# A change to a kernel

A Trainium2 kernel in raw Bass. Each change is traced through the code before it is run; then its result is given, and at the end why.

## The inputs

From the reference program:

~~~python
D_MODEL = 1024
BATCH = 1
SEQ = 256
DEPTH = 1
CTX_LEN = 256
GRID_W = 64
D_RNN = 1024
RNN_HEADS = 4
RNN_HEAD_DIM = D_RNN // RNN_HEADS
CONV_W = 4
LRU_C = 8.0
D_POOL = 1024
POOL_WINDOWS = (2, 4, 8, 16)
POOL_GROUP = D_POOL // len(POOL_WINDOWS)
IN_COLS = 2 * D_RNN + D_POOL + 2 * D_MODEL
N_EXPERTS = 32
TOP_K = 4
D_FF = 1024
SWIGLU_LIMIT = 7.0
SWIGLU_ALPHA = 1.702
EPS = 1e-6
kernel_name = 'hybrid_rglru_pool_moe_block'
_drawn_inputs = setup_inputs
def setup_inputs(seed: int = 0) -> dict:
    key = jax.random.key(seed)
    ks = iter(jax.random.split(key, 40))
    f32 = jnp.float32
    L = DEPTH
    def nrm(shape, scale):
        return jax.random.normal(next(ks), shape, f32) * scale
    def gain(shape):
        return 1.0 + 0.05 * jax.random.normal(next(ks), shape, f32)
    u = jax.random.uniform(next(ks), (L, 2, D_RNN), f32, minval=0.9, maxval=0.999)
    a0 = u ** (1.0 / LRU_C)
    lam = jnp.log(a0) - jnp.log1p(-a0)
    return {
        'x': nrm((BATCH, SEQ, D_MODEL), 1.0),
        'c': nrm((BATCH, D_MODEL), 1.0),
        'ctx': nrm((BATCH, CTX_LEN, D_MODEL), 1.0),
        'c_ctx': nrm((D_MODEL,), 1.0),
        'w_mod': nrm((L, D_MODEL, 6 * D_MODEL), 0.5 * D_MODEL ** -0.5),
        'b_mod': nrm((L, 6 * D_MODEL), 0.02),
        'norm_pre_mix': gain((L, D_MODEL)),
        'norm_post_mix': gain((L, D_MODEL)),
        'norm_pre_ffn': gain((L, D_MODEL)),
        'norm_post_ffn': gain((L, D_MODEL)),
        'w_in': nrm((L, D_MODEL, IN_COLS), D_MODEL ** -0.5),
        'conv_w': nrm((L, CONV_W, D_RNN), CONV_W ** -0.5),
        'conv_b': nrm((L, D_RNN), 0.02),
        'lru_wa': nrm((L, 2, RNN_HEADS, RNN_HEAD_DIM, RNN_HEAD_DIM), RNN_HEAD_DIM ** -0.5),
        'lru_ba': nrm((L, 2, D_RNN), 0.02),
        'lru_wx': nrm((L, 2, RNN_HEADS, RNN_HEAD_DIM, RNN_HEAD_DIM), RNN_HEAD_DIM ** -0.5),
        'lru_bx': nrm((L, 2, D_RNN), 0.02),
        'lru_lambda': lam,
        'pool_w': nrm((L, len(POOL_WINDOWS), POOL_GROUP, POOL_GROUP), POOL_GROUP ** -0.5),
        'pool_scale': 1.0 + 0.1 * jax.random.normal(next(ks), (L, D_POOL), f32),
        'w_rnn_proj': nrm((L, D_RNN, D_MODEL), D_RNN ** -0.5),
        'w_pool_proj': nrm((L, D_POOL, D_MODEL), D_POOL ** -0.5),
        'w_out': nrm((L, D_MODEL, D_MODEL), D_MODEL ** -0.5),
        'router_w': nrm((L, D_MODEL, N_EXPERTS), D_MODEL ** -0.5),
        'router_b': nrm((L, N_EXPERTS), 0.01),
        'exp_w1': nrm((L, N_EXPERTS, D_MODEL, 2 * D_FF), D_MODEL ** -0.5),
        'exp_b1': nrm((L, N_EXPERTS, 2 * D_FF), 0.02),
        'exp_w2': nrm((L, N_EXPERTS, D_FF, D_MODEL), D_FF ** -0.5),
        'exp_b2': nrm((L, N_EXPERTS, D_MODEL), 0.02),
    }
def setup_inputs(seed=0):
    import zlib
    import numpy as np
    out = dict(_drawn_inputs(seed))
    spreads = {}
    factors = {'norm_post_ffn': 4.13, 'lru_ba': 8.0, 'lru_bx': 8.0, 'exp_b1': 8.0, 'exp_b2': 8.0}
    for name, (base, spread) in spreads.items():
        noise = np.random.default_rng([zlib.crc32(name.encode()), seed]).standard_normal(out[name].shape)
        drawn = base * np.exp(spread * noise) if base else spread * noise
        out[name] = __import__('jax').numpy.asarray(drawn.astype(out[name].dtype))
    for name, factor in factors.items():
        out[name] = (out[name] * factor).astype(out[name].dtype)
    return out
~~~

## The kernel

This version passes the check below. Parts that the changes do not touch are left out, as marked.

~~~python
from contextlib import ExitStack
import numpy as np
import concourse.bass as bass
from concourse import mybir
F32 = mybir.dt.float32
I32 = mybir.dt.int32
U32 = mybir.dt.uint32
ALU = mybir.AluOpType
ACT = mybir.ActivationFunctionType
AX = mybir.AxisListType
ds = bass.ds
P = 128
D = 1024
KT = D // P
SEQ = 256
CTX = 256
TOK = CTX + SEQ
TT = SEQ // P
# ... lines 19 to 24 left out
E = 32
TOPK = 4
SLOTS = 64
MORE = 16
# ... lines 29 to 32 left out
NP = E + 1
# ... lines 34 to 36 left out
EPS = 1e-6
# ... lines 38 to 40 left out
CW = KT * CHUNK
BANK = 512
HALF = 512
# ... lines 44 to 80 left out
def build(nc, I, out):
    ctx = ExitStack()
    with ctx:
        def sb(name, shape, dt=F32):
            return ctx.enter_context(nc.sbuf_tensor(name, shape, dt))
        def sem(name):
            return ctx.enter_context(nc.semaphore(name))
# ... lines 88 to 94 left out
        RB = sb("RB", [P, 1408])
# ... lines 96 to 98 left out
        psum = [ctx.enter_context(nc.psum_tensor(f"bank{b}", [P, BANK], F32)) for b in range(8)]
        ident = sb("ident", [P, P])
        ones = sb("ones", [P, P])
        upper = sb("upper", [P, P])
# ... lines 103 to 111 left out
        small = sb("small", [P, 160])
# ... lines 113 to 133 left out
        x1 = x1b[:, :].rearrange("p (t d) -> p t d", t=TT)
        vtok = vtokb[:, :].rearrange("p (t d) -> p t d", t=TT)
        mG = temps[:, 2048:4096].rearrange("p (t d) -> p t d", t=TT)
        vT = temps[:, 0:2048].rearrange("p (j t) -> p j t", j=KT)
        scratch = slot(M2, D)
        modrow = temps[:, 0:HALF]
        iotaI = nc.alloc_sbuf_tensor_at("iotaI", [P, 512], I32, offset=RB_at)
        acc = [slot(ACC), slot(ACC + 1)]
        row = {"g1": slot(ROWS_AT, D), "sc2": arena[:, ROWS_AT * CW + D:(ROWS_AT + 1) * CW], "sh2": b2buf[:, :], "g2": g2row[:, :]}
        ACC_ROWS = [("g1", "sh2"), ("sc2", "g2")]
# ... lines 144 to 155 left out
        brow = {g: arena[:, TMP * CW + n * D:TMP * CW + (n + 1) * D] for n, g in enumerate(("g1", "sh2", "sc2", "g2"))}
        nrow = {g: arena[:, TMP * CW + (n + 4) * D:TMP * CW + (n + 5) * D] for n, g in enumerate(("g1", "sc2", "g2"))}
# ... lines 158 to 160 left out
        lg = RB[:, 0:64].rearrange("p (t e) -> p t e", t=TT)
        mx = RB[:, 64:80].rearrange("p (t k) -> p t k", t=TT)
        ixf = RB[:, 80:96].rearrange("p (t k) -> p t k", t=TT)
        ew = RB[:, 96:104].rearrange("p (t k) -> p t k", t=TT)
        mask = RB[:, 128:192].rearrange("p (t e) -> p t e", t=TT)
        oh = RB[:, 192:448].rearrange("p (t k e) -> p t k e", t=TT, k=TOPK)
        ohw = RB[:, 448:704].rearrange("p (t k e) -> p t k e", t=TT, k=TOPK)
        cnt = RB[0:MORE, 704:736]
        ovr = RB[0:MORE, 736:832].rearrange("p (r e) -> p r e", r=3)
        ovs = RB[0:MORE, 832:864]
        inc = RB[0:MORE, 864:896]
        combT = RB[0:E, 896:1152]
        posr = RB[0:MORE, 1152:1248].rearrange("p (r e) -> p r e", r=3)
        exc = RB[0:MORE, 1248:1280]
        look = RB[0:MORE, 192:384].rearrange("p (q n) -> p q n", q=2)
        tabf = RB[0:MORE, 384:386]
        turn = RB[0:MORE, 448:480]
        place = RB[0:MORE, 480:512]
        same = RB[0:MORE, 544:576]
        pick, away, back = (RB[0:MORE, 512 + n:513 + n] for n in range(3))
        ixu = sb("ixu", [P, 16], U32)
        b2s = b2buf[0:E, :]
        rank_v = rank[:, :].rearrange("p (t e) -> p t e", t=TT)
        comb_v = comb[:, :].rearrange("p (t e) -> p t e", t=TT)
        sel = hot[:, 0:128].rearrange("p (t c) -> p t c", t=TT)
        selw = hot[:, 128:384].rearrange("p (t c) -> p t c", t=TT)
        gt = hot[:, 384:640]
        xg = temps[:, 0:512].rearrange("p (h j c) -> p h j c", h=2, j=4)
        xgt = temps[:, 512:1024]
        actT = temps[:, 1024:1536].rearrange("p (h j c) -> p h j c", h=2, j=4)
        yS = temps[:, 1536:2048]
        glu, sg, lin, actf = (temps[:, 2048 + q * HALF:2560 + q * HALF] for q in range(4))
        mout = temps[:, 0:2048].rearrange("p (t d) -> p t d", t=TT)
        wo_w = [slot(n).rearrange("p (k n) -> p k n", k=2) for n in OUT_SLOTS]
        bselq = bsel[:, :].rearrange("p (q c) -> p q c", q=4)
        ring_landed = [sem(f"ring_landed{r}") for r in range(RING)]
        expert_landed = [sem(f"expert_landed{n}") for n in range(WSLOTS)]
        vecs_landed, tokens_landed, late_landed = sem("vecs_landed"), sem("tokens_landed"), sem("late_landed")
        xres_landed, b2_landed = sem("xres_landed"), sem("b2_landed")
        w_used = sem("w_used")
        mod_landed = [sem(f"mod_landed{n}") for n in range(KT)]
        gm_landed = [sem(f"gm_landed{q}") for q in range(4)]
        mod_used, mod_turned, gm_done, uT_act, uT_dve = (
# ... lines 204 to 209 stand in the diff
        actT_done, actT_ready = sem("actT_done"), sem("actT_ready")
        out_written = sem("out_written")
        consts_ready, pads_ready = sem("consts_ready"), sem("pads_ready")
        job_done = sem("job_done")
        read_act, read_dve = sem("read_act"), sem("read_dve")
        ssq_ready, rstd_var, rstd_root, tok_scaled = sem("ssq_ready"), sem("rstd_var"), sem("rstd_root"), sem("tok_scaled")
        silu_th, silu_ready = sem("silu_th"), sem("silu_ready")
        lam_abs, lam_exp, lru_consts = sem("lam_abs"), sem("lam_exp"), sem("lru_consts")
        mod_ready = sem("mod_ready")
        conv_done = sem("conv_done")
        gates_done, gates_read, coef_ready, lru_done = sem("gates_done"), sem("gates_read"), sem("coef_ready"), sem("lru_done")
        gelu_ready, yrnn_ready, pool_ready = sem("gelu_ready"), sem("yrnn_ready"), sem("pool_ready")
        merged_ready = sem("merged_ready")
        ssq2_ready, var2, root2, x1_ready, v_ready, ssq3_ready, var3, root3 = (
            sem(n) for n in ("ssq2_ready", "var2", "root2", "x1_ready", "v_ready", "ssq3_ready", "var3", "root3"))
        neg_max, exps_ready, mask_ready, comb_ready = (
            sem(n) for n in ("neg_max", "exps_ready", "mask_ready", "comb_ready"))
        table_ready, table_done, items_ready = sem("table_ready"), sem("table_done"), sem("items_ready")
        sel_ready, selw_ready, gather_done = sem("sel_ready"), sem("selw_ready"), sem("gather_done")
        glu_ready, sig_ready, act_ready = sem("glu_ready"), sem("sig_ready"), sem("act_ready")
        spread_done, gt_ready, y_ready, scatter_done = (
            sem(n) for n in ("spread_done", "gt_ready", "y_ready", "scatter_done"))
        ssq4_ready, var4, root4, out_ready = sem("ssq4_ready"), sem("var4"), sem("root4"), sem("out_ready")
        act_warm = sem("act_warm")
        act_chain, dve_chain, pool_chain, tail_chain = sem("act_chain"), sem("dve_chain"), sem("pool_chain"), sem("tail_chain")
        plan = front_plan()
        number, reads = {}, {"A": 0, "V": 0}
        read_at = []
        for kind, n, reader in plan:
            if kind == "lru":
                continue
            number[kind, n] = len(read_at)
            reads[reader] += 1
            read_at.append((reader, reads[reader]))
        JOBS = len(read_at)
        TAIL_BANK = {("rk", 0): 6, ("vt", 2): 0, ("vt", 3): 1, ("lg", 1): 7, ("rk", 1): 6}
        BANK_AFTER = {("rk", 0): ("vt", 1), ("lg", 1): ("lg", 0), ("rk", 1): ("rk", 0)}
        def bank_of(kind, n):
            return psum[TAIL_BANK.get((kind, n), 4 + number[kind, n] % 4)]
        def read_of(kind, n):
            reader, count = read_at[number[kind, n]]
            return (read_act if reader == "A" else read_dve), count
# ... lines 252 to 318 left out
        def _(sp):
            def load_expert(q, e, c):
                s = (q * CPI + c) % WSLOTS
                sp.dma_start(wslot[s], expert_src(e, c)).then_inc(expert_landed[s], 16)
            load_vectors(sp, (ROWS1 + ROWS2)[0::2])
            for k in range(KT):
                sp.dma_start(slot(MOD_SLOTS[k]), w_mod[k * P:(k + 1) * P, 0:CW]).then_inc(mod_landed[k], 16)
            for n, parts in enumerate(chunks):
                if n >= RING:
                    sp.wait_ge(*chunk_used(n - RING))
                else:
                    sp.wait_ge(mod_used, n + 1)
                at = RING_SLOTS[n % RING] * CW
                for src, o in parts:
# ... lines 333 to 338 left out
                    sp.dma_start(dst, src).then_inc(ring_landed[n % RING], 16)
                if n == chunk_no["mr", 3]:
                    sp.wait_ge(lru_done, 2 * HEADS)
                    for g, c in (("g1", 2), ("sh2", 3), ("sc2", 4), ("g2", 5)):
                        sp.dma_start(brow[g], xrows(I["b_mod"][0:1, c * D:(c + 1) * D])).then_inc(brow_landed, 16)
                    for g, name in (("g1", "norm_post_mix"), ("sc2", "norm_pre_ffn"), ("g2", "norm_post_ffn")):
                        sp.dma_start(nrow[g], xrows(I[name])).then_inc(brow_landed, 16)
                if n == chunk_no["pp", 2]:
                    sp.wait_ge(job_done, number["mp", 3] + 1)
                    load_expert(0, 0, 0)
                    load_expert(0, 0, 1)
                if n == chunk_no["pp", 3]:
                    sp.wait_ge(job_done, number["pw", 3] + 1)
                    load_expert(0, 0, 2)
                    load_expert(0, 0, 3)
                if n == chunk_no["rp", 0]:
                    sp.wait_ge(job_done, number["rs", 7] + 1)
                    for c in range(4):
                        sp.dma_start(wo_w[c], I["w_out"][0, c * 256:(c + 1) * 256, :].rearrange(
                            "(k p) n -> p k n", p=P)).then_inc(wo_landed, 16)
            sp.wait_ge(rows_ready, 1)
            for c in range(4, 8):
                load_expert(0, 0, c)
            for c in range(RING):
                sp.wait_ge(*chunk_used(NF - RING + c))
                load_expert(0, 0, 8 + c)
            sp.dma_start(x1, I["x"][0].rearrange("(t p) d -> p t d", p=P)).then_inc(xres_landed, 16)
            sp.wait_ge(wo_done, 2 * TT)
            for c in range(4):
                load_expert(1, 1, c)
            sp.wait_ge(ssq3_ready, TT)
            load_expert(1, 1, 4)
            sp.wait_ge(v_ready, TT)
            sp.dma_start(b2s, I["exp_b2"][0]).then_inc(b2_landed, 16)
            load_expert(1, 1, 5)
            for q in range(1, E - 1):
                if q == FETCHED:
                    sp.wait_ge(items_ready, 1)
                e = q if q < FETCHED else sp.value_load(tabE[0:1, q + (q > TWICE):q + (q > TWICE) + 1], min_val=0, max_val=E - 1)
                for c in range(CPI):
                    n = q * CPI + c - WSLOTS
                    if n >= 0:
                        sp.wait_ge(w_used, place_done(n // CPI) * CPI + n % CPI + 1)
                        load_expert(q, e, c)
            last_item = sp.value_load(more[0:1, 0:1], min_val=0, max_val=MORE - 1) + (NP - 1)
            with sp.Fori(NP - 1, last_item + 1) as i:
                e = sp.value_load(tabE[0:1, ds(i, 1)], min_val=0, max_val=E - 1)
                for c in range(CPI):
# ... lines 387 to 395 stand in the diff
            chain = [0]
            def link(ins):
                chain[0] += 1
                ins.then_inc(pool_chain, 1)
                pool.wait_ge(pool_chain, chain[0])
            pool.dma_start(xin[:, 0:2, :], I["ctx"][0].rearrange("(t p) d -> p t d", p=P)).then_inc(tokens_landed, 16)
            pool.dma_start(xin[:, 2:4, :], I["x"][0].rearrange("(t p) d -> p t d", p=P)).then_inc(tokens_landed, 16)
            g.memset(ident[:, :], 0.0)
            g.memset(upper[:, :], 1.0)
            g.memset(sT[:, :], 0.0)
            link(g.memset(ones[:, :], 1.0))
            g.affine_select(out=ident[:, :], in_=ident[:, :], compare_op=ALU.not_equal, fill=1.0, base=0,
                            pattern=[[-1, P]], channel_multiplier=1)
            g.affine_select(out=upper[:, :], in_=upper[:, :], compare_op=ALU.is_gt, fill=0.0, base=0,
# ... lines 410 to 431 left out
            unit = ident[:, :].rearrange("p (q e) -> p e q", q=4)
            def bias_rows_of(e):
                one = unit[:, ds(e, 1), :].rearrange("p a q -> p q a").broadcast_to([P, 4, SLOTS])
# ... lines 435 to 444 left out
            last_item = pool.value_load(more[0:1, 0:1], min_val=0, max_val=MORE - 1) + (NP - 1)
            with pool.Fori(FIXED, last_item) as i:
# ... lines 447 to 449 left out
        def _(pe):
            mm = nc.tensor.matmul
            job = [0]
            def start_job(kind, n):
# ... lines 454 to 460 left out
                if m >= 4:
                    reader, count = read_at[m - 4]
                    pe.wait_ge(read_act if reader == "A" else read_dve, count)
                return psum[4 + m % 4]
            def end_job(ins):
                job[0] += 1
                ins.then_inc(job_done, 1)
# ... lines 468 to 491 left out
            def bank_read(b):
                pe.wait_ge(*read_of(*max((key for key in number if bank_of(*key) is psum[b]), key=lambda key: number[key])))
# ... lines 494 to 504 left out
            for kind, n, _ in plan:
# ... lines 506 to 534 left out
                elif kind == "xt":
                    for t in range(4):
                        last = nc.tensor.transpose(b[:, t * P:(t + 1) * P], xin[:, t, n * P:(n + 1) * P], ident[:, :])
                    end_job(last)
                elif kind == "xr":
                    w = arrive("xr", n - n % 2).rearrange("p (k n) -> p k n", k=KT)
                    j = n % 2
                    for k in range(KT):
                        if n == 0:
                            pe.wait_ge(uT_act if k % 2 else uT_dve, k // 2 + 1)
                        last = mm(b[:, :], w[:, k, j * P:(j + 1) * P], uT[:, k, :], start=(k == 0), stop=(k == KT - 1))
                    end_job(last)
                elif kind in ("xp", "gg", "mr", "mp", "rp", "pp"):
                    if kind == "rp" and n == 0:
                        pe.wait_ge(yrnn_ready, 1)
                    if kind == "pp" and n == 0:
                        pe.wait_ge(read_act, read_at[number["pw", 3]][1])
                    w = arrive(kind, n).rearrange("p (k n) -> p k n", k=KT)
                    src = {"rp": gT, "pp": ypT}.get(kind, uT[:, :, CTX:TOK])
                    for j in range(2):
                        for k in range(KT):
                            last = mm(b[:, j * SEQ:(j + 1) * SEQ], w[:, k, j * P:(j + 1) * P], src[:, k, :],
                                      start=(k == 0), stop=(k == KT - 1))
                    end_job(last)
                elif kind == "pw":
# ... lines 560 to 563 left out
                    for j in range(2):
                        for k in range(2):
                            last = mm(b[:, j * SEQ:(j + 1) * SEQ], w[:, n, k, j * P:(j + 1) * P],
                                      xpp[:, n, k * ROWS:(k + 1) * ROWS, PAD:PAD + ROW], start=(k == 0), stop=(k == 1))
                    end_job(last)
                elif kind == "rs":
                    pe.wait_ge(gm_done, 16)
                    end_job(mm(b[:, :], ones[:, :], acc[n // 4][:, n % 4 * HALF:(n % 4 + 1) * HALF], start=True, stop=True))
                elif kind == "vt":
# ... lines 573 to 581 left out
                    if n == 2:
                        first_bias()
                        fill(psum[0], FILL[0])
                    pe.wait_ge(v_ready, t + 1)
                    for j in range(4):
                        k = 4 * q + j
                        last = nc.tensor.transpose(b[:, j * P:(j + 1) * P], vtok[:, t, k * P:(k + 1) * P], ident[:, :])
                    end_job(last)
                elif kind == "lg":
# ... lines 591 to 595 left out
                    pe.wait_ge(read_act, read_at[number["vt", 2 * n]][1])
                    pe.wait_ge(read_dve, read_at[number["vt", 2 * n + 1]][1])
                    for k in range(KT):
                        last = mm(b[:, 0:E], vT[:, k, n * P:(n + 1) * P], rw[:, k * E:(k + 1) * E],
                                  start=(k == 0), stop=(k == KT - 1))
                    end_job(last)
                elif kind == "rk" and n == 0:
                    wo(1, 1, 6, KT)
                    pe.wait_ge(mask_ready, 1)
                    end_job(mm(b[:, 0:E], upper[:, :], mask[:, 0, :], start=True, stop=True))
                elif kind == "rk":
# ... lines 607 to 615 stand in the diff
                for t in range(TT):
                    last = nc.tensor.transpose(psum[0][0:E, t * P:(t + 1) * P], comb_v[:, t, :], ident[:, :])
# ... lines 618 to 626 stand in the diff
                pe.wait_ge(xgt_ready, n + 1)
                b = psum[1] if isinstance(n, int) and n == 0 else psum[4]
                for j in range(4):
                    last = nc.tensor.transpose(b[:, j * P:(j + 1) * P], xgt[:, j * P:(j + 1) * P], ident[:, :])
                last.then_inc(xT_done, 1)
            def first_map(i):
                for k in range(KT):
                    s = slot_of(i, k)
                    pe.wait_ge(expert_landed[s], landed_at(i, k))
                    for q in range(2):
                        for h in range(2):
                            last = mm(psum[4 + q][h * SLOTS:(h + 1) * SLOTS, :], xg[:, k // 4, k % 4, :],
                                      wslot[s][:, q, h * HALF:(h + 1) * HALF], start=False, stop=(k == KT - 1))
                    last.then_inc(w_used, 1)
            def second_map(i):
                for c in range(8, 12):
                    s = slot_of(i, c)
                    pe.wait_ge(expert_landed[s], landed_at(i, c))
                    for kk in range(2):
                        k = 2 * (c % 4) + kk
                        for h in range(2):
                            last = mm(psum[6][h * SLOTS:(h + 1) * SLOTS, :], actT[:, k // 4, k % 4, :],
                                      wslot[s][:, kk, h * HALF:(h + 1) * HALF], start=(k == 0), stop=(k == KT - 1))
                    last.then_inc(w_used, 1)
            def scatter(n):
                pe.wait_ge(gt_ready, n + 1)
                pe.wait_ge(y_ready, n + 1)
                for t in range(TT):
                    for h in range(2):
                        r = slice(h * SLOTS, (h + 1) * SLOTS)
# ... lines 657 to 664 stand in the diff
                        mm(psum[2 * t + half][:, :], combT[:, t * P:(t + 1) * P], b2s[:, half * 512:(half + 1) * 512],
                           start=True, stop=False, skip_group_check=True)
            def item(i, first=False, last=False):
                pe.wait_ge(bsel_ready, i + 1)
                pe.wait_ge(xg_ready, i + 1)
                if not first:
                    pe.wait_ge(gt_ready, i)
# ... lines 672 to 680 stand in the diff
                if first:
                    pe.wait_ge(items_ready, 1)
                for j in range(4):
                    turned = nc.tensor.transpose(psum[7][:, j * P:(j + 1) * P], actf[:, j // 2 * 256 + j % 2:j // 2 * 256 + 256:2], ident[:, :])
                turned.then_inc(actT_done, 1)
                if not last:
                    turn_tokens(i + 1)
                pe.wait_ge(selw_ready, i + 1)
                for t in range(TT):
                    turned = nc.tensor.transpose(psum[5][:, t * P:(t + 1) * P], selw[:, t, :], ident[:, :])
# ... lines 691 to 707 stand in the diff
            last_item = pe.value_load(more[0:1, 0:1], min_val=0, max_val=MORE - 1) + (NP - 1)
            with pe.Fori(FIXED, last_item) as i:
                item(i)
            item(last_item, last=True)
            scatter(last_item)
        @block.scalar
        def _(act):
# ... lines 715 to 717 left out
            def link(ins):
                chain[0] += 1
                ins.then_inc(act_chain, 1)
                act.wait_ge(act_chain, chain[0])
            def job_of(kind, n):
                act.wait_ge(job_done, number[kind, n] + 1)
                return bank_of(kind, n)
            act.wait_ge(read_dve, 1)
            a.activation(small[:, 0:16], vecT[:, 0:16], ACT.Tanh, scale=0.5).then_inc(silu_th, 1)
# ... lines 727 to 729 left out
            for t in range(4):
                ins = a.activation(tmp(6).rearrange("p j t -> p (j t)"), xin[:, t, :], ACT.Square, accum_out=stat[:, t:t + 1])
# ... lines 732 to 734 left out
            a.activation(stat[:, 8:12], stat[:, 4:8], ACT.Sqrt).then_inc(rstd_root, 1)
            for q in range(4):
                act.dma_start(b1r[q * E:(q + 1) * E, :], I["exp_b1"][0][:, q * HALF:(q + 1) * HALF]).then_inc(late_landed, 16)
# ... lines 738 to 740 left out
            for k in range(1, KT, 2):
                b = job_of("xt", k)
                a.activation(uT[:, k, :], b[:, :], ACT.Copy).then_inc(read_act, 1)
            act.wait_ge(mod_ready, 1)
            for k in range(1, KT, 2):
                act.wait_ge(read_act, read_at[number["xt", k]][1])
# ... lines 747 to 753 left out
            def take_xr(j):
# ... lines 755 to 757 left out
                a.activation(xrp[:, j % 2, :, 2:2 + CTX], b[:, :].rearrange("p (s t) -> p s t", s=2),
                             ACT.Copy).then_inc(read_act, 1)
# ... lines 760 to 762 left out
            for s in range(2 * HEADS):
# ... lines 764 to 767 left out
                for j in range(2):
                    c = d * KT + 2 * h + j
                    a.activation(thr[:, j, :], psum[j][:, :], ACT.Tanh, bias=lamw[:, 64 + c:65 + c], scale=0.5)
                    ins = a.activation(thi[:, j, :], psum[2 + j][:, :], ACT.Tanh, bias=lamw[:, 80 + c:81 + c], scale=0.5)
# ... lines 772 to 780 left out
                a.activation(rt, tnh, ACT.Sqrt).then_inc(coef_ready, 1)
                if s < 4:
                    take_xr(s + 4)
                else:
# ... lines 785 to 788 left out
                    ins = a.activation(xpp[:, gi, :, PAD:PAD + ROW], b[:, :].rearrange("p (r q) -> p r q", q=ROW), ACT.Copy)
                    ins.then_inc(read_act, 1)
            for c in range(4):
                b = job_of("gg", c)
                a.activation(x1b[:, c * 512:(c + 1) * 512], b[:, :], ACT.Copy).then_inc(read_act, 1)
            act.wait_ge(read_act, read_at[number["gg", 3]][1])
# ... lines 795 to 801 left out
            for gi in range(4):
                b = job_of("pw", gi)
                for j in range(2):
                    c = COL["pool_scale"] + 2 * gi + j
                    ins = a.activation(ypT[:, 2 * gi + j, :], b[:, j * SEQ:(j + 1) * SEQ], ACT.Copy,
                                       scale=vecT[:, c:c + 1])
                ins.then_inc(read_act, 1)
            for n in range(8):
                b = job_of("rs", n)
                r = row[ACC_ROWS[n // 4][n % 4 // 2]]
                a.activation(r[:, n % 2 * HALF:(n % 2 + 1) * HALF], b[:, :], ACT.Copy).then_inc(read_act, 1)
            a.activation(stat[:, 16:18], ones[:, 0:2], ACT.Sqrt).then_inc(act_warm, 1)
            act.wait_ge(act_warm, 1)
            act.wait_ge(merged_ready, 4)
            def square_mix(t, h):
                act.wait_ge(wo_done, 2 * t + h + 1)
                a.activation(scratch[:, h * HALF:(h + 1) * HALF], psum[2 * t + h][:, :], ACT.Square, scale=0.5,
                             accum_out=small[:, 64 + 2 * t + h:65 + 2 * t + h]).then_inc(ssq2_ready, 1)
                act.wait_ge(ssq2_ready, 2 * t + h + 1)
            def roots(t):
                act.wait_ge(var2, t + 1)
                a.activation(stat[:, 16 + t:17 + t], stat[:, 14 + t:15 + t], ACT.Sqrt).then_inc(root2, 1)
                act.wait_ge(x1_ready, t + 1)
                a.activation(scratch[:, :], x1[:, t, :], ACT.Square,
                             accum_out=stat[:, 20 + t:21 + t]).then_inc(ssq3_ready, 1)
                act.wait_ge(ssq3_ready, t + 1)
                act.wait_ge(var3, t + 1)
                a.activation(stat[:, 24 + t:25 + t], stat[:, 22 + t:23 + t], ACT.Sqrt).then_inc(root3, 1)
            def take_turned(t):
                b = job_of("vt", 2 * t)
                a.activation(vT[:, 0:4, t * P:(t + 1) * P], b[:, :].rearrange("p (j t) -> p j t", j=4),
                             ACT.Copy).then_inc(read_act, 1)
# ... lines 834 to 837 left out
            take_turned(0)
            square_mix(1, 1)
            roots(1)
            take_turned(1)
            for t in range(TT):
                act.wait_ge(neg_max, t + 1)
                a.activation(ew[:, t, :], mx[:, t, 0:TOPK], ACT.Exp, bias=stat[:, 28 + t:29 + t],
# ... lines 845 to 851 stand in the diff
            def item(i, last=False):
                act.wait_ge(glu_ready, i + 1)
                a.activation(sg, glu, ACT.Sigmoid, scale=ALPHA).then_inc(sig_ready, 1)
                if not last:
# ... lines 856 to 861 stand in the diff
            for i in range(FIXED):
                item(i)
            act.wait_ge(items_ready, 1)
            last_item = act.value_load(more[0:1, 0:1], min_val=0, max_val=MORE - 1) + (NP - 1)
# ... lines 866 to 882 stand in the diff
            chain = [0]
            def link(ins):
                chain[0] += 1
                ins.then_inc(dve_chain, 1)
                dve.wait_ge(dve_chain, chain[0])
            def job_of(kind, n):
                dve.wait_ge(job_done, number[kind, n] + 1)
# ... lines 890 to 893 left out
            v.tensor_copy(vecT[:, :], b[:, 0:NVEC]).then_inc(read_dve, 1)
            dve.wait_ge(read_dve, 1)
# ... lines 896 to 903 left out
            th = small[:, 0:16].rearrange("p (s k) -> p s k", s=2)
# ... lines 905 to 907 left out
            v.tensor_scalar(stat[:, 4:8], stat[:, 0:4], 1.0 / D, EPS, ALU.mult, ALU.add).then_inc(rstd_var, 1)
            dve.wait_ge(rstd_root, 1)
            link(v.reciprocal(stat[:, 8:12], stat[:, 8:12]))
            for t in range(4):
                v.tensor_scalar(xin[:, t, :], xin[:, t, :], stat[:, 8 + t:9 + t], None, ALU.mult).then_inc(tok_scaled, 1)
            for k in range(0, KT, 2):
                b = job_of("xt", k)
                v.tensor_copy(uT[:, k, :], b[:, :]).then_inc(read_dve, 1)
            dve.wait_ge(mod_used, KT)
            v.tensor_copy(modrow, psum[0][:, :]).then_inc(modrow_ready, 1)
            dve.wait_ge(mod_turned, 1)
            bm = col("b_mod", 0, 16).rearrange("p (q j s) -> p q j s", q=4, s=1).broadcast_to([P, 4, 4, 2])
            link(v.tensor_tensor(modT[:, :].rearrange("p (q j s) -> p q j s", q=4, s=2),
                                 psum[1][:, :].rearrange("p (j q s) -> p q j s", j=4, q=4)[:, :, :, 0:2], bm, ALU.add))
# ... lines 922 to 935 left out
            link(v.reciprocal(L(3), L(3)))
# ... lines 937 to 949 left out
            def conv(j):
                dve.wait_ge(read_act, read_at[number["xr", j]][1])
# ... lines 952 to 954 left out
                for w in range(1, CONV):
                    ins = v.scalar_tensor_tensor(o, x[:, :, w:w + CTX], col("conv_w", w * KT + j), o,
# ... lines 957 to 973 left out
            for s in range(2 * HEADS):
# ... lines 975 to 995 left out
                if d:
                    link(ins)
                    for j in range(2):
                        q = 2 * h + j
                        ins = v.tensor_tensor(hT[:, q, :], hT[:, q, :], hs[:, j, CTX:TOK][:, ::-1], ALU.add)
# ... lines 1001 to 1015 left out
            for gi in range(4):
                dve.wait_ge(read_act, read_at[number["xp", gi]][1])
# ... lines 1018 to 1039 left out
            dve.wait_ge(read_act, read_at[number["rs", 7]][1])
            dve.wait_ge(brow_landed, 16 * 7)
            for g in ("g1", "sh2", "sc2", "g2"):
                ins = v.tensor_tensor(row[g], row[g], brow[g], ALU.add)
            link(ins)
            v.scalar_tensor_tensor(row["g1"], row["g1"], 0.5, nrow["g1"], ALU.mult, ALU.mult)
            v.scalar_tensor_tensor(row["sc2"], row["sc2"], 1.0, nrow["sc2"], ALU.add, ALU.mult)
            v.tensor_tensor(row["g2"], row["g2"], nrow["g2"], ALU.mult).then_inc(rows_ready, 1)
            dve.wait_ge(rows_ready, 1)
            for c in range(4):
                r = slice(c * 512, (c + 1) * 512)
                if c == 0:
                    dve.wait_ge(read_act, read_at[number["mp", 3]][1])
                b = job_of("pp", c)
                v.scalar_tensor_tensor(m2[:, r], m2[:, r], 1.0, b[:, :], ALU.add, ALU.mult).then_inc(read_dve, 1)
            for c in range(4):
                r = slice(c * 512, (c + 1) * 512)
                b = job_of("rp", c)
                v.scalar_tensor_tensor(m1[:, r], m1[:, r], 1.0, b[:, :], ALU.add, ALU.mult).then_inc(read_dve, 1)
                dve.wait_ge(read_dve, read_at[number["rp", c]][1])
                v.tensor_tensor(m1[:, r], m1[:, r], m2[:, r], ALU.add).then_inc(merged_ready, 1)
            def one_hot(e, r):
                for t in range(TT):
                    ins = v.tensor_scalar(sel[:, t, :], slotno[:, ds(r * 128, SLOTS)], rank[:, ds(e + t * E, 1)], None,
                                          ALU.is_equal)
                ins.then_inc(sel_ready, 1)
            def weighted(e, r):
                for t in range(TT):
# ... lines 1068 to 1071 left out
            def mix_half(t, h):
                dve.wait_ge(ssq2_ready, 2 * t + h + 1)
                r = slice(h * HALF, (h + 1) * HALF)
                return v.tensor_tensor(mG[:, t, r], psum[2 * t + h][:, :], row["g1"][:, r], ALU.mult)
            def tokens_of(t):
                dve.wait_ge(ssq2_ready, 2 * t + 2)
                link(v.tensor_tensor(stat[:, 12 + t:13 + t], small[:, 64 + 2 * t:65 + 2 * t], small[:, 65 + 2 * t:66 + 2 * t], ALU.add))
                v.tensor_scalar(stat[:, 14 + t:15 + t], stat[:, 12 + t:13 + t], 1.0 / D, EPS, ALU.mult, ALU.add).then_inc(var2, 1)
                link(mix_half(t, 1))
                dve.wait_ge(root2, t + 1)
                link(v.reciprocal(stat[:, 18 + t:19 + t], stat[:, 16 + t:17 + t]))
                dve.wait_ge(xres_landed, 16)
                v.scalar_tensor_tensor(x1[:, t, :], mG[:, t, :], stat[:, 18 + t:19 + t], x1[:, t, :],
                                       ALU.mult, ALU.add).then_inc(x1_ready, 1)
                dve.wait_ge(x1_ready, t + 1)
                link(v.tensor_tensor(vtok[:, t, :], x1[:, t, :], row["sc2"], ALU.mult))
                dve.wait_ge(ssq3_ready, t + 1)
                v.tensor_scalar(stat[:, 22 + t:23 + t], stat[:, 20 + t:21 + t], 1.0 / D, EPS, ALU.mult, ALU.add).then_inc(var3, 1)
                dve.wait_ge(root3, t + 1)
                link(v.reciprocal(stat[:, 26 + t:27 + t], stat[:, 24 + t:25 + t]))
                v.scalar_tensor_tensor(vtok[:, t, :], vtok[:, t, :], stat[:, 26 + t:27 + t], row["sh2"],
                                       ALU.mult, ALU.add).then_inc(v_ready, 1)
            def route(t):
                b = job_of("vt", 2 * t + 1)
                v.tensor_copy(vT[:, 4:8, t * P:(t + 1) * P], b[:, :].rearrange("p (j t) -> p j t", j=4)).then_inc(read_dve, 1)
                b = job_of("lg", t)
                v.tensor_tensor(lg[:, t, :], b[:, 0:E], rb[:, :], ALU.add).then_inc(read_dve, 1)
                dve.wait_ge(read_dve, read_at[number["lg", t]][1])
                link(v.max(mx[:, t, :], lg[:, t, :]))
                link(v.max_index(ixu[:, 8 * t:8 * t + 8], mx[:, t, :], lg[:, t, :]))
                link(v.tensor_copy(ixf[:, t, :], ixu[:, 8 * t:8 * t + 8]))
                xb = ixf[:, t, 0:TOPK].rearrange("p (k e) -> p k e", e=1).broadcast_to([P, TOPK, E])
                link(v.tensor_tensor(oh[:, t], ib, xb, ALU.is_equal))
                v.tensor_reduce(mask[:, t, :], oh[:, t].rearrange("p k e -> p e k"), AX.X, ALU.add).then_inc(mask_ready, 1)
                v.tensor_scalar(stat[:, 28 + t:29 + t], mx[:, t, 0:1], -1.0, None, ALU.mult).then_inc(neg_max, 1)
            def take_rank(t):
# ... lines 1108 to 1118 stand in the diff
            route(0)
# ... lines 1120 to 1128 stand in the diff
                ins = v.tensor_scalar(ew[:, t, :], ew[:, t, :], small[:, 48 + t:49 + t], None, ALU.mult)
            link(ins)
            for t in range(TT):
                wb = ew[:, t, :].rearrange("p (k e) -> p k e", e=1).broadcast_to([P, TOPK, E])
                ins = v.tensor_tensor(ohw[:, t], oh[:, t], wb, ALU.mult)
            link(ins)
# ... lines 1135 to 1141 stand in the diff
            num = ecol[0:MORE, 0:E]
            link(v.tensor_tensor(turn, ovr[:, 0, :], num, ALU.mult))
            link(v.tensor_reduce(pick, turn, AX.X, ALU.max))
            link(v.tensor_scalar(pick, pick, float(FETCHED), None, ALU.max))
            v.tensor_scalar(away, pick, -float(TWICE), None, ALU.add)
            v.tensor_scalar(back, pick, -1.0, float(TWICE), ALU.mult, ALU.add)
            link(v.scalar_tensor_tensor(ovr[:, 0, :], num, pick, ovr[:, 0, :], ALU.not_equal, ALU.mult))
# ... lines 1149 to 1154 left out
            link(v.tensor_tensor_scan(inc, ones[0:MORE, 0:E], ovs, 0.0, ALU.mult, ALU.add))
# ... lines 1156 to 1158 left out
            for r in range(3):
                ins = v.scalar_tensor_tensor(posr[:, r, :], exc, float(r + 1), ovr[:, r, :], ALU.add, ALU.mult)
            link(ins)
            for q, vals in enumerate((ecol, rcol)):
                ins = v.scalar_tensor_tensor(look[:, q, :], posr.rearrange("p r e -> p (r e)"), jcol[0:MORE, 0:1],
                                             vals[0:MORE, :], ALU.is_equal, ALU.mult)
            link(ins)
            v.tensor_reduce(tabf, look, AX.X, ALU.add).then_inc(table_ready, 1)
            dve.wait_ge(ct_done, 1)
            v.tensor_copy(combT, psum[0][0:E, 0:SEQ]).then_inc(ct_read, 1)
# ... lines 1169 to 1171 left out
            dve.wait_ge(table_done, 1)
            v.tensor_copy(tabE[:, NP:ITEMS], psum[7][0:1, 0:MORE])
            v.tensor_copy(tabR[:, NP:ITEMS], psum[7][0:1, MORE:2 * MORE]).then_inc(items_ready, 1)
# ... lines 1175 to 1177 left out
            def item(i, last=False):
# ... lines 1179 to 1181 left out
                if not last:
                    if isinstance(i, int):
# ... lines 1184 to 1192 left out
                v.tensor_scalar(glu, psum[4][:, :], LIMIT, None, ALU.min).then_inc(glu_ready, 1)
                dve.wait_ge(glu_ready, i + 1)
                dve.wait_ge(sig_ready, i + 1)
                step(v.tensor_tensor(sg, glu, sg, ALU.mult), 1)
                step(v.tensor_scalar(lin, psum[5][:, :], LIMIT, -LIMIT, ALU.min, ALU.max), 2)
                v.scalar_tensor_tensor(actf, lin, 1.0, sg, ALU.add, ALU.mult).then_inc(act_ready, 1)
                dve.wait_ge(actT_done, i + 1)
                v.tensor_copy(actT, psum[7][:, :].rearrange("p (j h c) -> p h j c", j=4, h=2)).then_inc(actT_ready, 1)
# ... lines 1201 to 1205 left out
            last_item = dve.value_load(more[0:1, 0:1], min_val=0, max_val=MORE - 1) + (NP - 1)
            with dve.Fori(FIXED, last_item) as i:
                item(i)
            item(last_item, last=True)
            fs = small[:, 32:36].rearrange("p (h t) -> p h t", t=TT)
            tail = [0]
            def then(ins):
# ... lines 1213 to 1231 stand in the diff
        "exp_w1", "exp_b1", "exp_w2", "exp_b2"]
def kernel(**inputs):
    import concourse.bacc as bacc
    from concourse.bass_utils import run_bass_kernel_spmd
    nc = bacc.Bacc("TRN2", target_bir_lowering=False, num_devices=1)
    arrays, aps = {}, {}
    for name in _INS:
# ... lines 1239 to 1241 left out
    out = nc.dram_tensor("out", (1, SEQ, D), F32, kind="ExternalOutput").ap()
# ... lines 1243 to 1245 left out
~~~

## The check

Each version is built for the chip and then run in the instruction-level simulator with its race detector on. The run must end, and the outputs must be finite and agree with the reference within bounds. A version can fail by a data race, a semaphore race, a deadlock, NaN or inf, wrong values, a read of memory that it has not written, or a refusal by the build. The simulator fills memory that was never written with NaN and refuses most reads of bytes that still belong to an earlier tile.

## Change 1, to the kernel above

~~~diff
--- before.py
+++ after.py
@@ -204,6 +204,8 @@
             sem(n) for n in ("mod_used", "mod_turned", "gm_done", "uT_act", "uT_dve"))
         modrow_ready, coef_read, wo_landed, wo_done = (
             sem(n) for n in ("modrow_ready", "coef_read", "wo_landed", "wo_done"))
+        mout_ready = sem("mout_ready")
+        cnt_done, cnt_read = sem("cnt_done"), sem("cnt_read")
         ct_done, ct_read = sem("ct_done"), sem("ct_read")
         brow_landed, rows_ready = sem("brow_landed"), sem("rows_ready")
         bsel_ready, xgt_ready, xT_done, xg_ready = sem("bsel_ready"), sem("xgt_ready"), sem("xT_done"), sem("xg_ready")
@@ -387,9 +389,11 @@
                     sp.wait_ge(w_used, (i - 1) * CPI + (c + 1))
                     load_expert(E - 2, e, c)
             for t in range(TT):
-                sp.wait_ge(out_ready, t + 1)
-                sp.dma_start(out[0, t * P:(t + 1) * P, :], x1[:, t, :]).then_inc(out_written, 16)
-            sp.wait_ge(out_written, 16 * TT)
+                for half in range(2):
+                    r = slice(half * HALF, (half + 1) * HALF)
+                    sp.wait_ge(out_ready, 2 * t + half + 1)
+                    sp.dma_start(out[0, t * P:(t + 1) * P, r], x1[:, t, r]).then_inc(out_written, 16)
+            sp.wait_ge(out_written, 16 * 2 * TT)
         @block.gpsimd
         def _(pool):
             g = nc.gpsimd
@@ -607,9 +611,9 @@
                     fill(b, FILL[2])
                     mm(b[:, 0:E], ones[:, :], mask[:, 0, :], start=True, stop=False)
                     pe.wait_ge(mask_ready, 2)
-                    mm(b[:, 0:E], upper[:, :], mask[:, 1, :], start=False, stop=True)
-                    mm(b[:, E:2 * E], ones[:, :], mask[:, 0, :], start=True, stop=False)
-                    end_job(mm(b[:, E:2 * E], ones[:, :], mask[:, 1, :], start=False, stop=True))
+                    end_job(mm(b[:, 0:E], upper[:, :], mask[:, 1, :], start=False, stop=True))
+                    mm(psum[2][:, 0:E], ones[:, :], mask[:, 0, :], start=True, stop=False)
+                    mm(psum[2][:, 0:E], ones[:, :], mask[:, 1, :], start=False, stop=True).then_inc(cnt_done, 1)
             def turn_weights():
                 pe.wait_ge(comb_ready, 1)
                 pe.wait_ge(*read_of("vt", 2))
@@ -618,9 +622,10 @@
                 last.then_inc(ct_done, 1)
             def gather(n):
                 pe.wait_ge(sel_ready, n + 1)
+                b = psum[3] if isinstance(n, int) and n == 0 else psum[6]
                 for t in range(TT):
                     for h in range(2):
-                        last = mm(psum[6][h * SLOTS:(h + 1) * SLOTS, :], sel[:, t, :], vtok[:, t, h * HALF:(h + 1) * HALF],
+                        last = mm(b[h * SLOTS:(h + 1) * SLOTS, :], sel[:, t, :], vtok[:, t, h * HALF:(h + 1) * HALF],
                                   start=(t == 0), stop=(t == TT - 1))
                 last.then_inc(gather_done, 1)
             def turn_tokens(n):
@@ -657,8 +662,16 @@
                         last = mm(psum[2 * t + h][:, :], gt[r, t * P:(t + 1) * P], yS[r, :],
                                   start=False, stop=False, skip_group_check=True)
                     last.then_inc(scatter_done, 1)
+            def turn_table():
+                pe.wait_ge(table_ready, 1)
+                bank_read(7)
+                for q in range(2):
+                    last = mm(psum[7][0:1, q * MORE:(q + 1) * MORE], tabf[:, q:q + 1], ident[0:MORE, 0:MORE],
+                              start=True, stop=True)
+                last.then_inc(table_done, 1)
             def bias_rows():
                 pe.wait_ge(ct_read, 1)
+                pe.wait_ge(cnt_read, 1)
                 pe.wait_ge(b2_landed, 16)
                 for t in range(TT):
                     for half in range(2):
@@ -672,9 +685,12 @@
                     bias_products()
                 first_map(i)
                 if first:
+                    turn_table()
                     bias_rows()
                 else:
                     scatter(i - 1)
+                if first:
+                    bank_read(6)
                 if not last:
                     gather(i + 1)
                 pe.wait_ge(act_ready, i + 1)
@@ -691,17 +707,10 @@
                 turned.then_inc(spread_done, 1)
                 pe.wait_ge(actT_ready, i + 1)
                 second_map(i)
-            bank_read(6)
             gather(0)
             pe.wait_ge(*read_of("vt", 3))
             turn_tokens(0)
             turn_weights()
-            pe.wait_ge(table_ready, 1)
-            bank_read(7)
-            for q in range(2):
-                last = mm(psum[7][0:1, q * MORE:(q + 1) * MORE], tabf[:, q:q + 1], ident[0:MORE, 0:MORE],
-                          start=True, stop=True)
-            last.then_inc(table_done, 1)
             item(0, first=True)
             for i in range(1, FIXED):
                 item(i)
@@ -845,7 +854,8 @@
                              accum_out=stat[:, 30 + t:31 + t]).then_inc(exps_ready, 1)
             def take_tokens(n):
                 act.wait_ge(gather_done, n + 1)
-                a.activation(xgt, psum[6][:, :], ACT.Copy).then_inc(xgt_ready, 1)
+                b = psum[3] if isinstance(n, int) and n == 0 else psum[6]
+                a.activation(xgt, b[:, :], ACT.Copy).then_inc(xgt_ready, 1)
                 act.wait_ge(xT_done, n + 1)
                 b = psum[1] if isinstance(n, int) and n == 0 else psum[4]
                 a.activation(xg, b[:, :].rearrange("p (j h c) -> p h j c", j=4, h=2), ACT.Copy).then_inc(xg_ready, 1)
@@ -856,6 +866,8 @@
                     take_tokens(i + 1)
                 act.wait_ge(spread_done, i + 1)
                 a.activation(gt, psum[5][:, 0:SEQ], ACT.Copy).then_inc(gt_ready, 1)
+                if last:
+                    a.activation(small[:, 40:42], ones[:, 0:2], ACT.Sqrt).then_inc(act_warm, 1)
                 act.wait_ge(w_used, i * CPI + CPI)
                 a.activation(yS, psum[6][:, :], ACT.Copy).then_inc(y_ready, 1)
             take_tokens(0)
@@ -866,17 +878,24 @@
             with act.Fori(FIXED, last_item) as i:
                 item(i)
             item(last_item, last=True)
-            a.activation(small[:, 40:42], ones[:, 0:2], ACT.Sqrt).then_inc(act_warm, 1)
-            for t in range(TT):
+            def square_out(t, half):
                 act.wait_ge(scatter_done, last_item * 2 + (t + 1))
-                for half in range(2):
-                    n = 2 * half + t
-                    a.activation(glu, psum[2 * t + half][:, :], ACT.Square,
-                                 accum_out=small[:, 32 + n:33 + n]).then_inc(ssq4_ready, 1)
-                    act.wait_ge(ssq4_ready, 2 * t + half + 1)
+                if half == 0:
+                    act.wait_ge(mout_ready, t + 1)
+                n = 2 * half + t
+                a.activation(glu, psum[2 * t + half][:, :], ACT.Square,
+                             accum_out=small[:, 32 + n:33 + n]).then_inc(ssq4_ready, 1)
+                act.wait_ge(ssq4_ready, 2 * t + (1 if half else 2))
+            def root_out(t):
+                act.wait_ge(var4, t + 1)
+                a.activation(small[:, 40 + t:41 + t], small[:, 38 + t:39 + t], ACT.Sqrt).then_inc(root4, 1)
             act.wait_ge(act_warm, 2)
-            act.wait_ge(var4, 1)
-            a.activation(small[:, 40:42], small[:, 38:40], ACT.Sqrt).then_inc(root4, 1)
+            square_out(0, 1)
+            square_out(0, 0)
+            square_out(1, 1)
+            root_out(0)
+            square_out(1, 0)
+            root_out(1)
         @block.vector
         def _(dve):
             v = nc.vector
@@ -1108,11 +1127,8 @@
                 b = job_of("rk", t)
                 dve.wait_ge(mask_ready, t + 1)
                 ins = v.scalar_tensor_tensor(rank_v[:, t, :], b[:, 0:E], 1.0, mask[:, t, :], ALU.add, ALU.mult)
-                if t == 0:
-                    ins.then_inc(read_dve, 1)
-                else:
-                    link(ins)
-                return b
+                ins.then_inc(read_dve, 1)
+                dve.wait_ge(*((read_dve, read_at[number["rk", t]][1])))
             mix_half(0, 0)
             tokens_of(0)
             mix_half(1, 0)
@@ -1120,9 +1136,10 @@
             tokens_of(1)
             take_rank(0)
             route(1)
-            b = take_rank(1)
+            take_rank(1)
             one_hot(0, 0)
-            v.tensor_copy(cnt, b[0:MORE, E:2 * E]).then_inc(read_dve, 1)
+            dve.wait_ge(cnt_done, 1)
+            v.tensor_copy(cnt, psum[2][0:MORE, 0:E]).then_inc(cnt_read, 1)
             dve.wait_ge(exps_ready, TT)
             link(v.reciprocal(small[:, 48:50], stat[:, 30:32]))
             for t in range(TT):
@@ -1135,7 +1152,7 @@
             v.tensor_reduce(comb_v, ohw.rearrange("p t k e -> p t e k"), AX.X, ALU.add).then_inc(comb_ready, 1)
             dve.wait_ge(comb_ready, 1)
             weighted(0, 0)
-            dve.wait_ge(read_dve, read_at[number["rk", 1]][1])
+            dve.wait_ge(cnt_read, 1)
             for r in range(3):
                 ins = v.tensor_scalar(ovr[:, r, :], cnt, float(SLOTS * (r + 1)), None, ALU.is_gt)
             link(ins)
@@ -1213,19 +1230,26 @@
                 tail[0] += 1
                 ins.then_inc(tail_chain, 1)
                 dve.wait_ge(tail_chain, tail[0])
+            def mout_half(t, half):
+                if half:
+                    dve.wait_ge(ssq4_ready, 2 * t + 1)
+                else:
+                    dve.wait_ge(scatter_done, last_item * 2 + (t + 1))
+                r = slice(half * HALF, (half + 1) * HALF)
+                return v.tensor_tensor(mout[:, t, r], psum[2 * t + half][:, :], row["g2"][:, r], ALU.mult)
             for t in range(TT):
+                mout_half(t, 0).then_inc(mout_ready, 1)
+                then(mout_half(t, 1))
+                dve.wait_ge(ssq4_ready, 2 * t + 2)
+                then(v.tensor_tensor(small[:, 36 + t:37 + t], small[:, 32 + t:33 + t], small[:, 34 + t:35 + t], ALU.add))
+                v.tensor_scalar(small[:, 38 + t:39 + t], small[:, 36 + t:37 + t], 1.0 / D, EPS, ALU.mult, ALU.add).then_inc(var4, 1)
+                dve.wait_ge(root4, t + 1)
+                then(v.reciprocal(small[:, 42 + t:43 + t], small[:, 40 + t:41 + t]))
+                dve.wait_ge(mout_ready, t + 1)
                 for half in range(2):
                     r = slice(half * HALF, (half + 1) * HALF)
-                    dve.wait_ge(ssq4_ready, 2 * t + half + 1)
-                    ins = v.tensor_tensor(mout[:, t, r], psum[2 * t + half][:, :], row["g2"][:, r], ALU.mult)
-            then(ins)
-            then(v.tensor_tensor(small[:, 36:38], fs[:, 0, :], fs[:, 1, :], ALU.add))
-            v.tensor_scalar(small[:, 38:40], small[:, 36:38], 1.0 / D, EPS, ALU.mult, ALU.add).then_inc(var4, 1)
-            dve.wait_ge(root4, 1)
-            then(v.reciprocal(small[:, 42:44], small[:, 40:42]))
-            for t in range(TT):
-                v.scalar_tensor_tensor(x1[:, t, :], mout[:, t, :], small[:, 42 + t:43 + t], x1[:, t, :],
-                                       ALU.mult, ALU.add).then_inc(out_ready, 1)
+                    v.scalar_tensor_tensor(x1[:, t, r], mout[:, t, r], small[:, 42 + t:43 + t], x1[:, t, r],
+                                           ALU.mult, ALU.add).then_inc(out_ready, 1)
 _INS = ["x", "c", "ctx", "c_ctx", "w_mod", "b_mod", "norm_pre_mix", "norm_post_mix", "norm_pre_ffn",
         "norm_post_ffn", "w_in", "conv_w", "conv_b", "lru_wa", "lru_ba", "lru_wx", "lru_bx", "lru_lambda",
         "pool_w", "pool_scale", "w_rnn_proj", "w_pool_proj", "w_out", "router_w", "router_b",
~~~

### Trace

1. Hunks in order.
 - Semaphores `mout_ready`, `cnt_done`, `cnt_read` added.
 - SP output: four half-row DMAs instead of two, final wait 64 instead of 32.
 - PE `rk` 1: rank stays in its bank, counts move to `psum[2][:, 0:E]`.
 - `gather(0)` and `take_tokens(0)`: bank 6 becomes bank 3.
 - `turn_table` becomes a function, run in item 0 after `first_map`. `bias_rows` gains a `cnt_read` wait.
 - `bank_read(6)` moves from before `gather(0)` to before `gather(1)`.
 - ACT: warm Sqrt moves into the last item; the tail squares go (0,1), (0,0), (1,1), (1,0) with roots per t.
 - DVE: `take_rank` always increments `read_dve` and waits on it; counts are read from bank 2; the tail is per t, with half-row outputs.

2. `take_rank(t)` waits `read_dve` for `read_at[number["rk", t]][1]`. Could that count be one not yet reached at t=0? This turns on where `rk` 0 sits in the plan. The `rk` 0 branch issues `wo(1, 1, 6, KT)`. `vt` 2 waits `v_ready` 2, which needs `tokens_of(1)`, which needs `ssq2_ready` 4 and so `wo_done` 4. In the passing code `rk` 0 must therefore precede `vt` 2, `vt` 3 and `lg` 1. The DVE reads are then vt1, lg0, rk0, vt3, lg1, rk1, and the code runs `route(0)`, `take_rank(0)`, `route(1)`, `take_rank(1)`. Each wait names exactly the increment just attached. The old count copy supplied the rk1 increment; the rank op now supplies it, so the total is unchanged.

3. Bank 2 counts. The last user of bank 2 is `wo(1,0)`. Its readers are ACT `square_mix(1,0)` and DVE `mix_half(1,0)`. The PE waits `mask_ready` 2 before `upper` with `mask[:, 1]`, and the count matmuls follow it. `mask_ready` 2 comes from `route(1)`, after `tokens_of(1)`, which waited `ssq2_ready` 4, so the ACT read is finished. `mix_half(1,0)` is earlier on the DVE. The Trainium skill's PSUM page calls the VectorE queue strict FIFO, and the linked ops of `tokens_of(1)` (which read all of `mG[:, 1, :]`) stand between. The old read is closed.

4. Count contents: the first matmul has start=True, the second accumulates `ones` with `mask[:, 1]`, and no other matmul in that bank falls between. `cnt_done` is on the second. DVE waits `cnt_done` 1, copies partitions 0:16, columns 0:32 to `cnt`, and increments `cnt_read`; `ovr` waits `cnt_read` 1. `bias_rows` overwrites bank 2 at t=1, half=0 with start=True, after `cnt_read` 1. `end_job` now sits on the last write into bank 6, so the DVE's rank read and the PE's count writes use different banks.

5. Bank 3 for `gather(0)`. The old contents are `wo(1,1)`, read by `square_mix(1,1)` and by `mix_half(1,1)`, which is linked. `sel_ready` 1 comes from `one_hot(0,0)`, after both. The gather writes rows 0:64 and 64:128, two quadrants each, so start=True for h=1 leaves h=0's bits alone. ACT reads `psum[3]` for n=0 under the same `isinstance` test and increments `xgt_ready`. `turn_tokens(0)` waits `xgt_ready` 1, and only later does `bias_rows` write bank 3. That order holds.

6. Bank 6 after the move. `gather(1)` inside item 0 is the first bank 6 write after `rk` 1 in the printed code; `second_map(0)` comes later. `if first: bank_read(6)` stands just before it and waits for the rk1 read. `gather(0)` needed that wait only for bank 6.

7. Could the later `turn_table` make a cycle? DVE goes `table_ready`, `ct_done`, `combT` copy, `ct_read`, then `table_done`, `items_ready`, then item 0. Before `turn_table`, the PE needs `ct`'s own input `comb_ready`, then `bsel_ready` 1, `xg_ready` 1 and `expert_landed` for k 0..7. `xg_ready` 1 comes from ACT through `gather_done` and `xT_done`. SP loads the item 0 chunks before its `items_ready` wait at q == FETCHED. The producer of `bsel_ready` 1 is in left-out lines, as are DVE lines 1169 to 1171; nothing printed ties either to `table_done`. `first_map(0)` writes banks 4 and 5 without a DVE read. Then come `turn_table`, `items_ready`, and the existing PE wait on it before bank 7 is used for the transposes. No printed cycle.

8. Does anything overwrite `tabf` or bank 7 before the moved read? `tabf` is RB columns 384:386; `combT` is 896:1152. Bank 7's prior reader, lg1, is covered by `bank_read(7)`. The first transpose into bank 7 is after `items_ready`, which is attached to the second DVE copy; the first copy precedes it on the same FIFO.

9. Tail, t=0. DVE `mout_half(0,0)` waits `scatter_done` L*2+1 (L = `last_item`) and reads bank 0, giving `mout_ready` 1. ACT `square_out(0,1)` meanwhile reads bank 1, `ssq4_ready` 1. ACT then waits `mout_ready` 1 and squares bank 0, `ssq4_ready` 2; DVE waits 1 and reads bank 1. No bank is shared at one time. DVE waits 2, adds small columns 32 and 34 (n = 2*half + t) and raises `var4` 1. ACT does `square_out(1,1)` on `scatter_done` L*2+2, `ssq4_ready` 3, which needs nothing from DVE, then `root_out(0)`, so `root4` 1 arrives.

10. Tail, t=1. DVE reads bank 2, `mout_ready` 2, while the last possible ACT read is bank 3. ACT squares bank 2 for `ssq4_ready` 4. DVE reads bank 3 after 3, adds columns 33 and 35 after 4, then `var4` 2, `root4` 2. The ACT waits are 1, 2, 3, 4, its own sequence. The `then` links count 1 to 6. The final ops wait `mout_ready` t+1 for half 0; half 1 was linked.

11. Buffers in the tail. `mout` t=0 covers temps 0:1024 (`xg`, `xgt`), whose last PE reads precede the scatter. `mout` t=1 covers 1024:2048 (`actT`, `yS`); `yS` is last read by the t=1 scatter, and both halves follow `scatter_done` L*2+2. `glu` starts at 2048, outside `mout`; its DVE uses come before `act_ready` and the scatter.

12. Warm Sqrt writes columns 40:42, raising `act_warm` from 1 to 2; ACT waits 2 before the roots rewrite them. It runs once, since `last=True` is called once. The `Copy` for `yS` after it is safe: the Trainium skill's ScalarE page has copy in every table set.

13. Output: `out_ready` rises 1..4 and SP waits 2t+half+1, the matching half. Four DMAs of disjoint halves raise `out_written` to 64, the only value waited for. `fs` is merely unused. Three more semaphores is small growth.

14. The riskiest new access is the count write into bank 2, closed before by `mask_ready` 2 behind `ssq2_ready` 4, and after by `cnt_read`. The crossed ACT/DVE reads of banks 0 to 3 are closed by `mout_ready` and `ssq4_ready`. What stays open is only the left-out `bsel_ready` and DVE lines of step 7. The forecast is a pass.

Verdict before the run: it passes the check (chance of passing: 90 in 100).

### Result

The version passed the check. It also gave the right result on a Trainium2 chip.

## Why change 1 passed

A near version deadlocked:

~~~text
DeadlockException: Deadlock detected!
simulate(): machine quiescent with 10 timeline(s) still parked — deadlock:
  The program has branches, so an instruction said to be still to come may never run.
  Core 0: ACT is stuck at I-7852 (Activation, kernel.py:886): mout_ready (Sem149) is 2 and must be >= 3. Everything found on this core that adds to it has run; DVE I-9795 (TensorTensor, kernel.py:1239) is the last in program order.
  Core 0: DVE is stuck at I-9800 (TensorTensor, kernel.py:1244): ssq4_ready (Sem212) is 3 and must be >= 4. ACT I-7852 (Activation, kernel.py:886) would add 1, but ACT is stuck at it.
[cut]
~~~

From that version to this one:

~~~diff
--- before.py
+++ after.py
@@ -882,5 +882,5 @@
                 act.wait_ge(scatter_done, last_item * 2 + (t + 1))
                 if half == 0:
-                    act.wait_ge(mout_ready, 2 * t + 1)
+                    act.wait_ge(mout_ready, t + 1)
                 n = 2 * half + t
                 a.activation(glu, psum[2 * t + half][:, :], ACT.Square,
~~~

The tail is the easiest place to break, because ACT and DVE cross over the same banks on counted semaphores. `mout_half(t, 0).then_inc(mout_ready, 1)` stands once per t, and the half 1 call carries only `then`, so `mout_ready` ends at 2. ACT's `act.wait_ge(mout_ready, t + 1)` asks for 1 and then 2, each with its own increment.

The near version asked for `2 * t + 1`, which is 1 and then 3. Trip t=0 was met. At t=1 the message has ACT stuck with `mout_ready` at 2 and needing 3, every increment found having run. ACT's squares of (0,1), (0,0) and (1,1) had raised `ssq4_ready` to 3. DVE, after its last `mout_half`, needs 4, and only the stuck `square_out(1, 0)` would add it. The two engines park for ever.

The wait cannot simply be absent. It keeps ACT off bank 2t until DVE has read it, and `ssq4_ready` at 2t+1 keeps DVE off bank 2t+1 until ACT has read it. The Trainium skill's PSUM page says that two engines reading one bank and quadrant at once collide. No run shows the version without that wait (not run). The deciding rule, that a wait may not exceed the increments available to it, comes from the code and the message.

The trace in hindsight. The forecast was right. Steps 9 and 10 decided it: they gave `mout_ready` one increment per t (1, then 2) and `ssq4_ready` the values 1 to 4, and recounting gives the same. The `then` links do come to 6, and `out_written` to 64. Step 7 rested on left-out lines for the producer of `bsel_ready` and for DVE work before `table_done`; the completed simulator run and the right chip result show no hang there. Step 2 inferred the plan's order from waits, since the plan itself is not printed.

To carry over. When a tail is split into halves and a new counted semaphore orders two engines, count the increments per trip and compare them with the wait at the first and last trip; here one increment per t permits `t + 1` and not `2 * t + 1`.
